# A change to a kernel

A Trainium2 kernel in Tile for eight cores. Each change is traced through the code before it is run; then its result is given, and at the end why.

## The inputs

From the reference program:

~~~python
D_MODEL = 1024
BATCH = 1
SEQ = 1024
DEPTH = 2
N_META = 16
D_MIX = 1024
FOURIER_HEADS = 4
FOURIER_HEAD_DIM = 64
D_FOURIER = FOURIER_HEADS * FOURIER_HEAD_DIM
POOL_WINDOWS = (2, 4, 8, 16)
N_POOL_GROUPS = 4
POOL_GROUP_DIM = 64
D_POOL = N_POOL_GROUPS * POOL_GROUP_DIM
MLA_HEADS = 4
QK_NOPE_DIM = 128
QK_ROPE_DIM = 64
V_HEAD_DIM = 128
D_ATTN = MLA_HEADS * V_HEAD_DIM
Q_LORA_RANK = 384
KV_LORA_RANK = 256
ROPE_THETA = 10000.0
QUERY_BLOCK = 128
NORM_EPS = 1e-6
IN_SIZES = (D_FOURIER, D_FOURIER, D_POOL, D_POOL, Q_LORA_RANK, KV_LORA_RANK, QK_ROPE_DIM, D_ATTN)
D_IN = 2 * D_FOURIER + 2 * D_POOL + Q_LORA_RANK + KV_LORA_RANK + QK_ROPE_DIM + D_ATTN
kernel_name = "hymba_fnet_pool_mla_encoder"
_drawn_inputs = setup_float32
def setup_float32(seed: int = 0) -> dict:
    key = jax.random.key(0)
    ks = jax.random.split(key, 13)
    f32 = jnp.float32
    nrm = lambda k, shape, fan: jax.random.normal(k, shape, f32) * (fan ** -0.5)
    return {
        "x": jax.random.normal(ks[0], (BATCH, SEQ, D_MODEL), f32),
        "meta_tokens": jax.random.normal(ks[1], (N_META, D_MODEL), f32),
        "norm_w": 1.0 + 0.02 * jax.random.normal(ks[2], (DEPTH, D_MODEL), f32),
        "w_in": nrm(ks[3], (DEPTH, D_MODEL, D_IN), D_MODEL),
        "fourier_w": nrm(ks[4], (DEPTH, FOURIER_HEADS, FOURIER_HEAD_DIM, FOURIER_HEAD_DIM), FOURIER_HEAD_DIM),
        "pool_w": nrm(ks[5], (DEPTH, N_POOL_GROUPS, POOL_GROUP_DIM, POOL_GROUP_DIM), POOL_GROUP_DIM),
        "pool_scale": 1.0 + 0.02 * jax.random.normal(ks[6], (DEPTH, D_POOL), f32),
        "q_norm_w": 1.0 + 0.02 * jax.random.normal(ks[7], (DEPTH, Q_LORA_RANK), f32),
        "w_uq": nrm(ks[8], (DEPTH, Q_LORA_RANK, MLA_HEADS * (QK_NOPE_DIM + QK_ROPE_DIM)), Q_LORA_RANK),
        "kv_norm_w": 1.0 + 0.02 * jax.random.normal(ks[9], (DEPTH, KV_LORA_RANK), f32),
        "w_ukv": nrm(ks[10], (DEPTH, KV_LORA_RANK, MLA_HEADS * (QK_NOPE_DIM + V_HEAD_DIM)), KV_LORA_RANK),
        "w_out": nrm(ks[11], (DEPTH, D_MIX, D_MODEL), D_MIX),
        "final_norm_w": 1.0 + 0.02 * jax.random.normal(ks[12], (D_MODEL,), f32),
    }
def setup_float32(seed=0):
    import zlib
    import numpy as np
    out = dict(_drawn_inputs(seed))
    spreads = {}
    factors = {'norm_w': 4.224,
     'pool_scale': 7.785,
     'q_norm_w': 8.0,
     'kv_norm_w': 8.0,
     'final_norm_w': 2.888}
    for name, (base, spread) in spreads.items():
        noise = np.random.default_rng([zlib.crc32(name.encode()), seed]).standard_normal(out[name].shape)
        drawn = base * np.exp(spread * noise) if base else spread * noise
        out[name] = __import__('jax').numpy.asarray(drawn.astype(out[name].dtype))
    for name, factor in factors.items():
        out[name] = (out[name] * factor).astype(out[name].dtype)
    return out
def setup_inputs():
    return {k: jnp.asarray(v).astype(jnp.bfloat16) for k, v in setup_float32(0).items()}
~~~

## The kernel

This version passes the check below.

~~~python
import numpy as np
import concourse.bass as bass
from concourse import mybir
F16 = mybir.dt.float16
F32 = mybir.dt.float32
BF = mybir.dt.bfloat16
AF = mybir.ActivationFunctionType
ALU = mybir.AluOpType
AX = mybir.AxisListType.X
G8 = [list(range(8))]
P = 128
NM = 16
N1 = 144
L = 1040
KD = 8
EPS = 1e-6
SCALE = 192.0 ** -0.5
OUT_S = 8.0
H_S = 1.0 / 16.0
MR = P - NM
GRP = [(0, 1, 2), (3, 4, 5), (6, 7)]
def input_shard_spec():
    return {"x": (None, ("core_a", "core_b", "hbm"), None)}
def _tables():
    pos = np.arange(L)
    tab = np.zeros((8, P, 9, 2, N1), np.float64)
    cs = np.zeros((8, P, N1), np.float64)
    band = np.zeros((8, P, 4, 3, N1), np.float64)
    inv = 1.0 / (10000.0 ** (np.arange(0, 64, 2) / 64.0))
    full = np.zeros((4, L, L))
    for g, w in enumerate((2, 4, 8, 16)):
        for t in range(L):
            lo, hi = max(0, t - w // 2), min(L, t + w // 2)
            full[g, lo:hi, t] += 1.0 / (hi - lo)
            full[g, t, t] -= 1.0
    for c in range(8):
        own = np.concatenate([NM + 128 * c + np.arange(128), np.arange(NM)])
        for r in range(9):
            rows = NM + 128 * r + np.arange(128) if r < 8 else np.arange(NM)
            ang = 2 * np.pi * ((rows[:, None] * own[None]) % L) / L
            lo = 0 if r < 8 else MR
            tab[c, lo:, r, 0] = np.cos(ang) / 32.0
            tab[c, lo:, r, 1] = np.sin(ang) / 32.0
        a = own[None].astype(np.float64) * inv[:, None]
        cs[c, 0:32] = np.cos(a)
        cs[c, 32:64] = np.cos(a)
        cs[c, 64:96] = -np.sin(a)
        cs[c, 96:128] = np.sin(a)
        edge = np.concatenate([NM + 128 * r + np.r_[0:8, 120:128] for r in range(8)])
        for g in range(4):
            sub = full[g][:, own]
            band[c, :, g, 0] = sub[NM + 128 * c: NM + 128 * c + 128]
            e = sub[edge].copy()
            e[16 * c: 16 * c + 16] = 0.0
            e[0:16, 128:] = sub[edge[0:16], 128:]
            band[c, :, g, 1] = e
            band[c, MR:, g, 2] = sub[:NM]
            if c == 0:
                band[c, :, g, 1][0:16, 128:] = 0.0
            else:
                band[c, :, g, 0][:, 128:] = 0.0
    c64 = 2 * np.pi * ((np.arange(64)[:, None] * np.arange(64)[None]) % 64) / 64
    misc = np.zeros((P, 5, P), np.float64)
    misc[:, 0] = np.eye(P)
    for b in range(2):
        misc[64 * b:64 * b + 64, 1, 64 * b:64 * b + 64] = np.cos(c64)
        misc[64 * b:64 * b + 64, 2, 64 * b:64 * b + 64] = np.sin(c64)
    ii = np.arange(P)
    misc[:, 3] = (ii[:, None] % 64) == (ii[None] % 64)
    misc[:, 4] = 1.0
    h = np.float16
    return (tab.reshape(8 * P, 9 * 2 * N1).astype(h), cs.reshape(8 * P, N1).astype(np.float32),
            band.reshape(8 * P, 4 * 3 * N1).astype(h), misc.reshape(P, 5 * P).astype(h))
def kernel(tc, ins, outs):
    nc = tc.nc
    tab_np, cs_np, band_np, misc_np = _tables()
    tab_d = nc.inline_tensor(tab_np, name="dft_tab")
    cs_d = nc.inline_tensor(cs_np, name="rope_tab")
    band_d = nc.inline_tensor(band_np, name="band_tab")
    misc_d = nc.inline_tensor(misc_np, name="misc_tab")
    from contextlib import ExitStack
    with ExitStack() as es:
        es.enter_context(tc.manual_schedule(engines={mybir.EngineType.PE, mybir.EngineType.SP}))
        Body(es, tc, ins, outs, tab_d, cs_d, band_d, misc_d).run()
class Body:
    def __init__(self, es, tc, ins, outs, tab_d, cs_d, band_d, misc_d):
        self.tc, self.nc, self.ins, self.outs = tc, tc.nc, ins, outs
        self.tab_d, self.cs_d, self.band_d, self.misc_d = tab_d, cs_d, band_d, misc_d
        self.cp = es.enter_context(tc.sbuf_pool(name="const", bufs=1))
        self.wp = es.enter_context(tc.sbuf_pool(name="work", bufs=1))
        self.ap = es.enter_context(tc.sbuf_pool(name="attn", bufs=2))
        self.pA = es.enter_context(tc.psum_pool(name="pA", bufs=2))
        self.pB = es.enter_context(tc.psum_pool(name="pB", bufs=4))
    def psA(self, shape, dt=F32, name="A"):
        return self.pA.tile(shape, dt, name=name, tag="A")
    def psB(self, shape, dt=F32, name="B"):
        return self.pB.tile(shape, dt, name=name, tag="B")
    def gated(self, gate, dma):
        if gate is not None:
            self.tc.add_manual_dep(
                dma.ins, gate.ins.name,
                mybir.DependencyInfo(mybir.DependencyClass.Sync, mybir.DependencyReason.DATA),
                reason="keep the gather ahead of this load on the DMA queues")
        return dma
    CH = [(1408, 1728), (1024, 1408), (0, 256), (512, 768), (1728, 2240), (256, 512), (768, 1024)]
    def load_chunk(self, l, i, gate=None):
        nc = self.nc
        a, b = self.CH[i]
        wi = self.ins["w_in"][l].rearrange("(k p) c -> p k c", p=P)
        t = self.cp.tile([P, KD, b - a], BF, name=f"w_in{l}_{a}", tag=f"w_in_{a}")
        self.w_in[l][(a, b)] = t
        self.gated(gate, nc.sync.dma_start(out=t[:], in_=wi[:, :, a:b]))
    def w(self, l, a, n=P):
        for (lo, hi), t in self.w_in[l].items():
            if lo <= a and a + n <= hi:
                return t[:, :, a - lo:a - lo + n]
    def load_early(self, l):
        nc, cp, ins = self.nc, self.cp, self.ins
        self.load_chunk(l, 0)
        t = cp.tile([P, 2, 4, 256], BF, name=f"w_ukv{l}")
        self.w_ukv.append(t)
        nc.sync.dma_start(out=t[:], in_=ins["w_ukv"][l].rearrange("(k p) (h c) -> p k h c", p=P, h=4))
        self.load_chunk(l, 1)
        t = cp.tile([P, 3, 4, 192], BF, name=f"w_uq{l}")
        self.w_uq.append(t)
        nc.sync.dma_start(out=t[:], in_=ins["w_uq"][l].rearrange("(k p) (h c) -> p k h c", p=P, h=4))
        self.load_chunk(l, 2)
        self.load_chunk(l, 3)
    def load_late(self, l, gate):
        nc, cp, ins = self.nc, self.cp, self.ins
        pid = self.pid
        if l == 0:
            self.gated(gate, nc.sync.dma_start(out=self.tab[:], in_=self.tab_d[bass.ds(pid * P, P), :].rearrange("p (r c) -> p r c", r=9)))
        for i in (4, 5, 6):
            self.load_chunk(l, i, gate)
        for b in range(2):
            for nm, t in (("fourier_w", self.fw_raw[l]), ("pool_w", self.pw_bd[l])):
                src = ins[nm][l].rearrange("(j b) c d -> b c j d", b=2)
                self.gated(gate, nc.sync.dma_start(out=t[64 * b:64 * b + 64, :, 64 * b:64 * b + 64], in_=src[b]))
        if l == 0:
            self.gated(gate, nc.sync.dma_start(out=self.band[:], in_=self.band_d[bass.ds(pid * P, P), :].rearrange("p (g r c) -> p g r c", g=4, r=3)))
        t = cp.tile([P, KD, 1024], BF, name=f"w_out{l}")
        self.w_out.append(t)
        wo = ins["w_out"][l].rearrange("(k p) c -> p k c", p=P)
        self.gated(gate, nc.sync.dma_start(out=t[:, 0:4], in_=wo[:, 0:4]))
        self.gated(gate, nc.sync.dma_start(out=t[:, 4:8], in_=wo[:, 4:8]))
    def run(self):
        tc, nc, cp, wp, ap, ins = self.tc, self.nc, self.cp, self.wp, self.ap, self.ins
        self.w_in = [{}, {}]
        self.w_ukv, self.w_uq, self.w_out = [], [], []
        self.fw_raw = [cp.tile([P, 2, P], BF, name=f"fw{l}") for l in range(2)]
        self.pw_bd = [cp.tile([P, 2, P], BF, name=f"pw{l}") for l in range(2)]
        x_sb = cp.tile([P, 1024], BF, name="x_sb")
        m_sb = cp.tile([P, 1024], BF, name="m_sb")
        vec = cp.tile([32, P], BF, name="vec")
        self.misc = misc = cp.tile([P, 5, P], F16, name="misc")
        self.cs = cs = cp.tile([P, N1], F32, name="cs")
        self.tab = cp.tile([P, 9, 2 * N1], F16, name="tab")
        self.band = cp.tile([P, 4, 3, N1], F16, name="band")
        ones_bf = self.ones_bf = cp.tile([P, P], BF, name="ones_bf")
        nc.vector.memset(ones_bf[:], 1.0)
        nc.vector.memset(m_sb[:], 0.0)
        eps1 = self.eps1 = cp.tile([P, 1], F32, name="eps1")
        nc.gpsimd.memset(eps1[:], EPS * H_S * H_S)
        eps2 = cp.tile([P, 1], F32, name="eps2")
        nc.gpsimd.memset(eps2[:], EPS / (OUT_S * OUT_S))
        pid0 = nc.scalar.partition_id()
        nc.sync.dma_start(out=x_sb[:], in_=ins["x"][0])
        nc.scalar.dma_start(out=misc[:], in_=self.misc_d[:, :].rearrange("p (a b) -> p a b", a=5))
        nc.scalar.dma_start(out=m_sb[MR:P], in_=ins["meta_tokens"][:, :])
        nc.scalar.dma_start(out=vec[0:16], in_=ins["norm_w"][:, :].rearrange("l (k p) -> (l k) p", p=P))
        nc.scalar.dma_start(out=vec[16:22], in_=ins["q_norm_w"][:, :].rearrange("l (k p) -> (l k) p", p=P))
        nc.scalar.dma_start(out=vec[22:26], in_=ins["kv_norm_w"][:, :].rearrange("l (k p) -> (l k) p", p=P))
        nc.scalar.dma_start(out=vec[26:30], in_=ins["pool_scale"][:, :].rearrange("l (k p) -> (l k) p", p=P))
        nc.scalar.preload_act_table_set("natural_log_exp_and_others")
        nc.scalar.dma_start(out=cs[:], in_=self.cs_d[bass.ds(pid0 * P, P), :])
        self.load_early(0)
        self.pid = nc.sync.partition_id()
        for l in range(2):
            nc.gpsimd.memset(self.fw_raw[l][:], 0.0)
            nc.gpsimd.memset(self.pw_bd[l][:], 0.0)
        def warm(n):
            wt = self.psA([P, P], name="warm")
            for i in range(n):
                nc.tensor.matmul(wt[:], ones_bf[:], ones_bf[:], start=True, stop=True)
        warm(24)
        ident = self.ident = misc[:, 0, :]
        self.dup64 = misc[:, 3, :]
        identb = self.identb = cp.tile([P, P], BF, name="identb")
        nc.vector.tensor_copy(identb[:], ident)
        self.ident_h = ident_h = cp.tile([P, P], F16, name="ident_h")
        nc.gpsimd.tensor_scalar(ident_h[:], ident, 1.0 / (H_S * OUT_S), None, op0=ALU.mult)
        self.zeros = cp.tile([P, P], F16, name="zeros")
        nc.gpsimd.memset(self.zeros[:], 0.0)
        self.Pr = [cp.tile([P, 9 * P], F16, name=f"Pr{i}") for i in range(3)]
        for t in self.Pr:
            nc.gpsimd.memset(t[:, 1024:1024 + MR], 0.0)
        self.qmz = cp.tile([P, 4, P], F16, name="qmz")
        nc.gpsimd.memset(self.qmz[:], 0.0)
        self.qrm = cp.tile([P, P], F16, name="qrm")
        nc.gpsimd.memset(self.qrm[:], 0.0)
        pxs = []
        for g, ds in enumerate(GRP):
            px = self.psB([P, len(ds), N1], name="px")
            for j, d in enumerate(ds):
                nc.tensor.matmul(px[:, j, 0:P], x_sb[:, d * P:(d + 1) * P], identb[:], start=True, stop=True)
                nc.tensor.matmul(px[:, j, P:N1], m_sb[:, d * P:(d + 1) * P], identb[:, MR:P], start=True, stop=True)
            pxs.append(px)
        pv = self.psB([P, 32], BF, name="pv")
        nc.tensor.transpose(pv[:, :30], vec[:30, :], identb[:30, :30])
        vcol = cp.tile([P, 32], F32, name="vcol")
        nc.vector.tensor_copy(vcol[:, :30], pv[:, :30])
        self.qnw = [vcol[:, 16:19], vcol[:, 19:22]]
        self.kvnw = [vcol[:, 22:24], vcol[:, 24:26]]
        self.psc = cp.tile([P, 4], F32, name="psc")
        nc.vector.tensor_scalar(self.psc[:], vcol[:, 26:30], 1.0 / OUT_S, None, op0=ALU.mult)
        self.nw = [vcol[:, 0:8], vcol[:, 8:16]]
        self.hT, self.xnT, self.sqx = [], [], []
        self.new_stream(0)
        for g, ds in enumerate(GRP):
            self.norm_group(0, pxs[g], ds)
        warm(24)
        self.mix = []
        self.layer(0)
        self.layer(1)
        pf = self.pf
        fs = cp.tile([P, 4], F32, name="fs")
        o_sb = cp.tile([P, 1024], BF, name="o_sb")
        nc.scalar.activation(o_sb[:], pf[:], AF.Square, scale=1.0 / 32.0, accum_out=fs[:, 0:1])
        nc.scalar.activation(fs[:, 1:2], fs[:, 0:1], AF.Ln, bias=eps2[:])
        nc.scalar.activation(fs[:, 2:3], fs[:, 1:2], AF.Exp, scale=-0.5)
        for half in range(2):
            sl = slice(half * 512, half * 512 + 512)
            nc.vector.scalar_tensor_tensor(o_sb[:, sl], pf[:, sl], fs[:, 2:3], self.fnw[:, sl], op0=ALU.mult, op1=ALU.mult)
        gO = self.w_out[0]
        with tc.collective(replica_groups=G8, shared_outs=[gO[:]], sems=1) as cc:
            inc = cc.remote_dma_broadcast_einops(gO[:], o_sb[:], remote_sem=cc.sems[0], repeat="R p f -> S p R f")
            cc.wait_inc(cc.sems[0], inc, acquire=[gO[:]])
        nc.sync.dma_start(out=self.outs[0][0].rearrange("(r p) c -> p r c", p=P), in_=gO[:])
    def new_stream(self, l):
        cp = self.cp
        self.hT.append(cp.tile([P, KD, N1], F16, name=f"hT{l}"))
        self.xnT.append(cp.tile([P, KD, N1], F16, name=f"xnT{l}", tag="xnT"))
        self.sqx.append(cp.tile([P, KD, N1], BF, name=f"sqx{l}", tag="sqx"))
    def norm_group(self, l, ps, ds):
        nc = self.nc
        h, x, sq = self.hT[l], self.xnT[l], self.sqx[l]
        sl = slice(ds[0], ds[-1] + 1)
        if l == 0:
            nc.vector.tensor_scalar(h[:, sl, :], ps, H_S, None, op0=ALU.mult)
        else:
            nc.vector.scalar_tensor_tensor(h[:, sl, :], ps, OUT_S * H_S, self.hT[0][:, sl, :], op0=ALU.mult, op1=ALU.add)
        for d in ds:
            if d % 3 == 2:
                nc.scalar.activation(x[:, d, :], h[:, d, :], AF.Copy, scale=self.nw[l][:, d:d + 1])
            else:
                nc.vector.tensor_scalar(x[:, d, :], h[:, d, :], self.nw[l][:, d:d + 1], None, op0=ALU.mult)
        nc.scalar.activation(sq[:, sl, :], h[:, sl, :], AF.Square)
    def layer(self, l):
        tc, nc, cp, wp, ap = self.tc, self.nc, self.cp, self.wp, self.ap
        NQ = N1 if l == 0 else P
        X = self.xnT[l]
        w_ukv, w_uq = self.w_ukv[l], self.w_uq[l]
        misc, cs, ident, ones_bf = self.misc, self.cs, self.ident, self.ones_bf
        psA, psB = self.psA, self.psB
        def proj(ps, lhs, n):
            for k in range(KD):
                nc.tensor.matmul(ps, lhs[:, k, :], X[:, k, :n], start=(k == 0), stop=(k == KD - 1))
        def rs(dst, src, tname):
            nc.scalar.activation(dst, src, AF.Ln)
            nc.scalar.activation(dst, dst, AF.Exp, scale=-0.5)
        sK = cp.tile([P, 5, P], F16, name=f"sK{l}")
        sV = cp.tile([P, 512], F16, name=f"sV{l}")
        sF = cp.tile([P, 288], F16, name=f"sF{l}")
        gK = cp.tile([P, 8, 640], F16, name=f"gK{l}", tag="gK")
        gV = cp.tile([P, 8, 512], F16, name=f"gV{l}", tag="gV")
        gF = cp.tile([P, 8, 288], F16, name=f"gF{l}", tag="gF")
        kM = wp.tile([P, 5, NM], F16, name="kM")
        mV = wp.tile([P, 512], F16, name="mV")
        wkr2 = wp.tile([P, KD, P], BF, name="wkr2")
        nc.vector.tensor_copy(wkr2[:, :, 0:64], self.w(l, 1664, 64))
        nc.vector.tensor_copy(wkr2[:, :, 64:96], self.w(l, 1696, 32))
        nc.vector.tensor_copy(wkr2[:, :, 96:128], self.w(l, 1664, 32))
        p0 = psB([P, 3, N1], name="p_kv")
        proj(p0[:, 0, :], self.w(l, 1408), N1)
        proj(p0[:, 1, :], self.w(l, 1536), N1)
        sq = wp.tile([P, 2, N1], BF, name="sq")
        nc.scalar.activation(sq[:], p0[:, 0:2, :], AF.Square)
        pms = psB([P, 2, N1], name="pms")
        for k in range(KD):
            nc.tensor.matmul(pms[:, 0, :], ones_bf[:], self.sqx[l][:, k, :], start=(k == 0), stop=(k == KD - 1))
        R1 = wp.tile([P, N1], F32, name="R1")
        we = wp.tile([P, N1], F32, name="we")
        nc.vector.tensor_scalar(we[:], pms[:, 0, :], EPS / 1024.0, EPS * EPS * H_S * H_S, op0=ALU.mult, op1=ALU.add)
        nc.scalar.activation(R1[:], pms[:, 0, :], AF.Ln, scale=1.0 / 1024.0, bias=self.eps1[:])
        nc.scalar.activation(R1[:], R1[:], AF.Exp, scale=-0.5)
        proj(p0[:, 2, :], wkr2[:], N1)
        for k in range(2):
            nc.tensor.matmul(pms[:, 1, :], ones_bf[:], sq[:, k, :], start=(k == 0), stop=(k == 1))
        Tk = wp.tile([P, N1], F32, name="Tk")
        nc.vector.scalar_tensor_tensor(Tk[:], pms[:, 1, :], 1.0 / 256.0, we[:], op0=ALU.mult, op1=ALU.add)
        rs(Tk[:], Tk[:], "tk")
        ckn = wp.tile([P, 2, N1], F16, name="ckn")
        for ct in range(2):
            nc.vector.scalar_tensor_tensor(ckn[:, ct, :], p0[:, ct, :], self.kvnw[l][:, ct:ct + 1], Tk[:], op0=ALU.mult, op1=ALU.mult)
        csR = wp.tile([P, N1], F32, name="csR")
        nc.vector.tensor_tensor(csR[:], cs[:], R1[:], op=ALU.mult)
        krp = wp.tile([P, N1], F16, name="krp")
        nc.vector.tensor_tensor(krp[:], p0[:, 2, :], csR[:], op=ALU.mult)
        pq3 = psB([P, 3, N1], name="p_q")
        for j in range(3):
            proj(pq3[:, j, :NQ], self.w(l, 1024 + j * P), NQ)
        sqq = wp.tile([P, 3, N1], BF, name="sqq")
        nc.scalar.activation(sqq[:, :, :NQ], pq3[:, :, :NQ], AF.Square)
        pk = [psB([P, 3, N1], name="pk0"), psB([P, 2, N1], name="pk1")]
        for h in range(4):
            o = pk[h // 3][:, h % 3, :]
            for ct in range(2):
                nc.tensor.matmul(o, w_ukv[:, ct, h, 0:128], ckn[:, ct, :], start=(ct == 0), stop=(ct == 1))
        nc.tensor.matmul(pk[1][:, 1, :], self.dup64, krp[:], start=True, stop=True)
        nc.vector.tensor_copy(sK[:, 0:3, :], pk[0][:, :, 0:P])
        nc.scalar.copy(sK[:, 3:5, :], pk[1][:, :, 0:P])
        nc.scalar.copy(kM[:, 0:3, :], pk[0][:, :, P:N1])
        nc.vector.tensor_copy(kM[:, 3:5, :], pk[1][:, :, P:N1])
        pvv = psA([P, 2, 512], name="pvv")
        for m in range(2):
            for ct in range(2):
                nc.tensor.matmul(pvv[:, m, :], ckn[:, ct, m * NM:m * NM + P], w_ukv[:, ct, :, 128:256], start=(ct == 0), stop=(ct == 1))
        nc.scalar.copy(sV[:], pvv[:, 0, :])
        nc.vector.tensor_copy(mV[:], pvv[:, 1, :])
        with tc.collective(replica_groups=G8, shared_outs=[gK[:], gV[:], gF[:]], sems=3) as cc:
            incs = [cc.remote_dma_broadcast_einops(gK[:], sK[:].rearrange("p a b -> p (a b)"), remote_sem=cc.sems[0], repeat="R p f -> S p R f")]
            incs.append(cc.remote_dma_broadcast_einops(gV[:], sV[:], remote_sem=cc.sems[1], repeat="R p f -> S p R f"))
            psq = psB([P, N1], name="psq")
            for k in range(3):
                nc.tensor.matmul(psq[:, :NQ], ones_bf[:], sqq[:, k, :NQ], start=(k == 0), stop=(k == 2))
            Tq = wp.tile([P, N1], F32, name="Tq")
            nc.vector.scalar_tensor_tensor(Tq[:, :NQ], psq[:, :NQ], 1.0 / 384.0, we[:, :NQ], op0=ALU.mult, op1=ALU.add)
            rs(Tq[:, :NQ], Tq[:, :NQ], "tq")
            cqn = wp.tile([P, 3, N1], F16, name="cqn")
            for k in range(3):
                nc.vector.scalar_tensor_tensor(cqn[:, k, :NQ], pq3[:, k, :NQ], self.qnw[l][:, k:k + 1], Tq[:, :NQ], op0=ALU.mult, op1=ALU.mult)
            wqr2 = wp.tile([P, 3, 4, P], BF, name="wqr2")
            nc.vector.tensor_copy(wqr2[:, :, :, 0:64], w_uq[:, :, :, 128:192])
            nc.vector.tensor_copy(wqr2[:, :, :, 64:96], w_uq[:, :, :, 160:192])
            nc.vector.tensor_copy(wqr2[:, :, :, 96:128], w_uq[:, :, :, 128:160])
            uT = wp.tile([P, 4, N1], F16, name="uT")
            pf_ = psB([P, 2, N1], name="p_f")
            proj(pf_[:, 0, :], self.w(l, 0), N1)
            proj(pf_[:, 1, :], self.w(l, 128), N1)
            R1b = R1[:, None, :].to_broadcast([P, 2, N1])
            nc.vector.tensor_tensor(uT[:, 0:2, :], pf_[:], R1b, op=ALU.mult)
            qn = wp.tile([P, 4, N1], F16, name="qn")
            qr = wp.tile([P, 4, N1], F16, name="qr")
            for hp in range(2):
                pq = psB([P, 2, N1], name="pq")
                pr = psB([P, 2, N1], name="pr")
                for hh in range(2):
                    h = hp * 2 + hh
                    for k in range(3):
                        nc.tensor.matmul(pq[:, hh, :NQ], w_uq[:, k, h, 0:128], cqn[:, k, :NQ], start=(k == 0), stop=(k == 2))
                for hh in range(2):
                    h = hp * 2 + hh
                    for k in range(3):
                        nc.tensor.matmul(pr[:, hh, :NQ], wqr2[:, k, h, :], cqn[:, k, :NQ], start=(k == 0), stop=(k == 2))
                nc.scalar.copy(qn[:, hp * 2:hp * 2 + 2, :NQ], pq[:, :, :NQ])
                nc.vector.tensor_tensor(qr[:, hp * 2:hp * 2 + 2, :NQ], pr[:, :, :NQ], cs[:, None, :NQ].to_broadcast([P, 2, NQ]), op=ALU.mult)
            if l == 0:
                qmz, qrm = self.qmz, self.qrm
                for h in range(4):
                    nc.gpsimd.tensor_copy(qmz[:, h, 32 * h:32 * h + NM], qn[:, h, P:N1])
                nc.gpsimd.tensor_copy(qrm[:].rearrange("p (h n) -> p h n", h=4)[:, :, 0:NM], qr[:, :, P:N1])
            pp_ = psB([P, 2, N1], name="p_p")
            proj(pp_[:, 0, :], self.w(l, 512), N1)
            proj(pp_[:, 1, :], self.w(l, 640), N1)
            nc.vector.tensor_tensor(uT[:, 2:4, :], pp_[:], R1b, op=ALU.mult)
            ptk = psB([P, 2, 2, P], F16, name="ptk")
            for m in range(2):
                for j in range(2):
                    nc.tensor.transpose(ptk[:, m, j, :], uT[:, j, m * NM:m * NM + P], ident)
            fM = wp.tile([P, 256], F16, name="fM")
            gate = nc.scalar.copy(sF[:, 0:256], ptk[:, 0].rearrange("p a b -> p (a b)"))
            nc.vector.tensor_copy(fM[:], ptk[:, 1].rearrange("p a b -> p (a b)"))
            ed = sF[:, 256:288].rearrange("p (a e) -> p a e", a=2)
            nc.gpsimd.tensor_copy(ed[:, :, 0:8], uT[:, 2:4, 0:8])
            nc.gpsimd.tensor_copy(ed[:, :, 8:16], uT[:, 2:4, 120:128])
            incs.append(cc.remote_dma_broadcast_einops(gF[:], sF[:], remote_sem=cc.sems[2], repeat="R p f -> S p R f"))
            cc.wait_inc(cc.sems[0], incs[0], acquire=[gK[:]])
            cc.wait_inc(cc.sems[1], incs[1], acquire=[gV[:]])
            cc.wait_inc(cc.sems[2], incs[2], acquire=[gF[:]])
        ptok = wp.tile([P, 3, 256], F16, name="ptok")
        pp2 = psB([P, 2, 2, P], F16, name="pp2")
        for m in range(2):
            for j in range(2):
                nc.tensor.transpose(pp2[:, m, j, :], uT[:, 2 + j, m * NM:m * NM + P], ident)
        nc.vector.tensor_copy(ptok[:, 0:2, :], pp2[:].rearrange("p m a b -> p m (a b)"))
        if l == 0:
            self.load_late(0, gate)
            self.load_early(1)
        w_out = self.w_out[l]
        gT = cp.tile([P, 8, N1], F16, name=f"gT{l}", tag="gT")
        mix = cp.tile([P, 8, N1], F16, name=f"mix{l}", tag="mix")
        gcols = [1728, 1856, 1984, 2112, 256, 384, 768, 896]
        def gates(grp):
            pg = psB([P, 3, N1], name="pg")
            n = len(grp)
            for j, gi in enumerate(grp):
                proj(pg[:, j, :NQ], self.w(l, gcols[gi]), NQ)
            sl = slice(grp[0], grp[-1] + 1)
            graw = ap.tile([P, 3, N1], F16, name="graw")
            gcl = ap.tile([P, 3, N1], F16, name="gcl")
            ge = ap.tile([P, 3, N1], F32, name="ge")
            nc.vector.tensor_tensor(graw[:, :n, :NQ], pg[:, :n, :NQ], R1[:, None, :NQ].to_broadcast([P, n, NQ]), op=ALU.mult)
            nc.vector.tensor_scalar(gcl[:, :n, :NQ], graw[:, :n, :NQ], -43.0, None, op0=ALU.max)
            nc.scalar.activation(ge[:, :n, :NQ], gcl[:, :n, :NQ], AF.Exp, scale=-1.0)
            nc.scalar.activation(ge[:, :n, :NQ], ge[:, :n, :NQ], AF.Ln, bias=1.0)
            nc.scalar.activation(gcl[:, :n, :NQ], ge[:, :n, :NQ], AF.Exp, scale=-1.0)
            nc.vector.tensor_tensor(gT[:, sl, :NQ], gcl[:, :n, :NQ], graw[:, :n, :NQ], op=ALU.mult)
        Zs = wp.tile([P, 2, 2, N1], F16, name="Zs")
        def fourier(ct):
            pz = psB([P, 2, N1], name="pz")
            for r in range(9):
                lhs = gF[:, r, ct * P:(ct + 1) * P] if r < 8 else fM[:, ct * P:(ct + 1) * P]
                rhs = self.tab[:, r, :].rearrange("p (a n) -> p a n", a=2)[:, :, :NQ]
                nc.tensor.matmul(pz[:, :, :NQ], lhs, rhs, start=(r == 0), stop=(r == 8))
            nc.vector.tensor_copy(Zs[:, ct, :, :NQ], pz[:, :, :NQ])
        def mixfp():
            nrm = 32.0 / np.sqrt(L * 64.0) / OUT_S
            fAB = wp.tile([P, 2, 2, P], F16, name="fAB")
            pab = psB([P, 2, 2, P], name="pab")
            for j in range(2):
                nc.tensor.matmul(pab[:, 0, j, :], misc[:, 1, :], self.fw_raw[l][:, j, :], start=True, stop=True)
                nc.tensor.matmul(pab[:, 1, j, :], misc[:, 2, :], self.fw_raw[l][:, j, :], start=True, stop=True)
            nc.scalar.activation(fAB[:, 0], pab[:, 0], AF.Copy, scale=float(nrm))
            nc.scalar.activation(fAB[:, 1], pab[:, 1], AF.Copy, scale=float(-nrm))
            edc = wp.tile([P, 2, 8, 16], F16, name="edc")
            nc.gpsimd.tensor_copy(edc[:], gF[:, :, 256:288].rearrange("p r (a e) -> p a r e", a=2))
            ped = psB([P, 256], F16, name="ped")
            for j in range(2):
                nc.tensor.transpose(ped[:, j * P:(j + 1) * P], edc[:, j].rearrange("p r e -> p (r e)"), ident)
            nc.vector.tensor_copy(ptok[:, 2, :], ped[:])
            py = psB([P, 2, N1], name="py")
            for ct in range(2):
                nc.tensor.matmul(py[:, ct, :NQ], fAB[:, 0, ct, :], Zs[:, ct, 0, :NQ], start=True, stop=False)
                nc.tensor.matmul(py[:, ct, :NQ], fAB[:, 1, ct, :], Zs[:, ct, 1, :NQ], start=False, stop=True)
            nc.vector.tensor_tensor(mix[:, 0:2, :NQ], py[:, :, :NQ], gT[:, 4:6, :NQ], op=ALU.mult)
            pls = wp.tile([P, 2, N1], F16, name="pls")
            for j in range(2):
                pp = psB([P, 2, N1], name="pp")
                for b in range(2):
                    g = 2 * j + b
                    for i, blk in enumerate((0, 2, 1)):
                        nc.tensor.matmul(pp[:, b, :NQ], ptok[:, i, j * P:(j + 1) * P], self.band[:, g, blk, :NQ], start=(i == 0), stop=(i == 2))
                for b in range(2):
                    sl = slice(64 * b, 64 * b + 64)
                    nc.scalar.copy(pls[sl, j, :NQ], pp[sl, b, :NQ])
            pyp = psB([P, 2, N1], name="pyp")
            for j in range(2):
                nc.tensor.matmul(pyp[:, j, :NQ], self.pw_bd[l][:, j, :], pls[:, j, :NQ], start=True, stop=True)
                nc.vector.scalar_tensor_tensor(mix[:, 2 + j, :NQ], pyp[:, j, :NQ], self.psc[:, 2 * l + j:2 * l + j + 1], gT[:, 6 + j, :NQ], op0=ALU.mult, op1=ALU.mult)
        tiles = [0, 1, 4, 2, 3] if l == 0 else [0, 1, 2, 3]
        nt = len(tiles)
        def qside(h):
            if h < 4:
                return [(qn[:, h, 0:P], h), (qr[:, h, 0:P], 4)]
            return [(self.qmz[:, hh, :], hh) for hh in range(4)] + [(self.qrm[:], 4)]
        psm = psB([P, 5, NM], name="psm")
        for h in tiles:
            q = qside(h)
            for c, (a, kk) in enumerate(q):
                nc.tensor.matmul(psm[:, h, :], a, kM[:, kk, :], start=(c == 0), stop=(c == len(q) - 1))
        Sm = wp.tile([P, 5, NM], F32, name="Sm")
        nc.vector.tensor_copy(Sm[:, 0:nt, :], psm[:, 0:nt, :])
        mM = wp.tile([P, 5], F32, name="mM")
        nc.vector.reduce_max(mM[:, 0:nt], Sm[:, 0:nt, :], axis=AX)
        PTs, Ss = {}, {}
        def score(i):
            h = tiles[i]
            q = qside(h)
            S = psA([P, 1024], name="S")
            for half in range(2):
                for c, (a, kk) in enumerate(q):
                    nc.tensor.matmul(S[:, half * 512:(half + 1) * 512], a, gK[:, half * 4:half * 4 + 4, kk * P:(kk + 1) * P], start=(c == 0), stop=(c == len(q) - 1))
            mx = ap.tile([P, 4], F32, name="mx")
            nc.vector.reduce_max(mx[:, 0:1], S[:, 0:512], axis=AX)
            nc.vector.tensor_scalar(mx[:, 1:2], mx[:, 0:1], mM[:, h:h + 1], None, op0=ALU.max)
            nc.vector.reduce_max(mx[:, 2:3], S[:, 512:1024], axis=AX)
            nc.vector.tensor_scalar(mx[:, 3:4], mx[:, 2:3], mx[:, 1:2], -SCALE, op0=ALU.max, op1=ALU.mult)
            Pr = self.Pr[i % 3]
            sm = ap.tile([P, 4], F32, name="sm")
            nc.scalar.activation(Pr[:, 0:1024], S[:], AF.Exp, bias=mx[:, 3:4], scale=SCALE, accum_out=sm[:, 1:2])
            nc.scalar.activation(Pr[:, 1024 + MR:], Sm[:, h, :], AF.Exp, bias=mx[:, 3:4], scale=SCALE, accum_out=sm[:, 0:1])
            nc.vector.tensor_tensor(sm[:, 2:3], sm[:, 0:1], sm[:, 1:2], op=ALU.add)
            nc.vector.reciprocal(sm[:, 3:4], sm[:, 2:3])
            nc.vector.tensor_scalar(Pr[:], Pr[:], sm[:, 3:4], None, op0=ALU.mult)
        def transp(i):
            Pr = self.Pr[i % 3]
            PT = PTs[i] = ap.tile([P, 9, P], F16, name="PT")
            pa = psB([P, 4, P], F16, name="pTa")
            pb = psB([P, 5, P], F16, name="pTb")
            for r in range(9):
                o = pa[:, r, :] if r < 4 else pb[:, r - 4, :]
                nc.tensor.transpose(o, Pr[:, r * P:(r + 1) * P], ident)
            nc.vector.tensor_copy(PT[:, 0:4, :], pa[:])
            nc.scalar.copy(PT[:, 4:9, :], pb[:])
        def pv_(i):
            h, PT = tiles[i], PTs[i]
            def vv(r, hh):
                return gV[:, r, hh * P:(hh + 1) * P] if r < 8 else mV[:, hh * P:(hh + 1) * P]
            if h < 4:
                po = psB([P, P], name="po")
                for r in range(9):
                    nc.tensor.matmul(po[:], vv(r, h), PT[:, r, :], start=(r == 0), stop=(r == 8))
                nc.vector.scalar_tensor_tensor(mix[:, 4 + h, 0:P], po[:], 1.0 / OUT_S, gT[:, h, 0:P], op0=ALU.mult, op1=ALU.mult)
            else:
                po = psB([P, 4, NM], name="pom")
                for hh in range(4):
                    for r in range(9):
                        nc.tensor.matmul(po[:, hh, :], vv(r, hh), PT[:, r, 32 * hh:32 * hh + NM], start=(r == 0), stop=(r == 8))
                nc.vector.scalar_tensor_tensor(mix[:, 4:8, P:N1], po[:], 1.0 / OUT_S, gT[:, 0:4, P:N1], op0=ALU.mult, op1=ALU.mult)
        if l == 0:
            def outproj(ks, last):
                if ks[0] == 0:
                    self.pho = psA([P, 2, 512], name="pho")
                    self.pho2 = psB([P, 2, N1], name="pho2")
                for g, ds in enumerate(GRP):
                    o = self.pho[:, g, 0:3 * N1].rearrange("p (a n) -> p a n", a=3) if g < 2 else self.pho2[:]
                    if ks[0] == 0:
                        nc.tensor.matmul(o, self.zeros[:], X[:, 0:len(ds), :], start=True, stop=False)
                    for j, d in enumerate(ds):
                        for k in ks:
                            nc.tensor.matmul(o[:, j, :], w_out[:, k, d * P:(d + 1) * P], mix[:, k, :], start=False, stop=(last and k == ks[-1] and j == len(ds) - 1))
                    if last:
                        self.norm_group(1, o, ds)
        else:
            def outproj(ks, last):
                if ks[0] == 0:
                    self.pf = psA([P, 1024], name="pfin")
                pf = self.pf
                for half in range(2):
                    sl = slice(half * 512, half * 512 + 512)
                    for k in ks:
                        nc.tensor.matmul(pf[:, sl], mix[:, k, 0:P], w_out[:, k, sl], start=(k == 0), stop=(last and k == ks[-1]))
                    if ks[0] == 0:
                        for dd in range(4):
                            d = half * 4 + dd
                            nc.tensor.matmul(pf[:, d * P:(d + 1) * P], self.hT[1][:, d, 0:P], self.ident_h[:], start=False, stop=False)
        F = [lambda: fourier(0), lambda: fourier(1), lambda: gates((0, 1, 2)), lambda: gates((3, 4, 5)), lambda: gates((6, 7)), mixfp]
        def fill(n=1):
            for _ in range(n):
                if F:
                    F.pop(0)()
        score(0)
        score(1)
        fill()
        transp(0)
        fill(2)
        pv_(0)
        for i in range(1, nt - 1):
            score(i + 1)
            transp(i)
            fill()
            pv_(i)
        fill(6)
        if l == 0:
            self.load_late(1, None)
            self.fnw = cp.tile([P, 1024], BF, name="fnw")
            nc.sync.dma_start(out=self.fnw[:], in_=self.ins["final_norm_w"][:].rearrange("(o d) -> o d", o=1).to_broadcast([P, 1024]))
            self.new_stream(1)
        outproj([0, 1, 2, 3] if l else [0, 1, 2, 3, 4, 5, 6], False)
        transp(nt - 1)
        if l:
            outproj([4, 5, 6], False)
        pv_(nt - 1)
        outproj([7], True)
~~~

## The check

Each version is built for the chip and then run in the instruction-level simulator with its race detector on. The run must end, and the outputs must be finite and agree with the reference within bounds. A version can fail by a data race, a semaphore race, a deadlock, NaN or inf, wrong values, a read of memory that it has not written, or a refusal by the build. The simulator fills memory that was never written with NaN and refuses most reads of bytes that still belong to an earlier tile. Tile gives a tile its slot at its first write; tiles of one tag take their slots in the order in which the code first writes them, while other ready work may be reordered; a deadlock over slots is found when the kernel is built.

## Change 1, to the kernel above

~~~diff
--- before.py
+++ after.py
@@ -80,7 +80,7 @@
     misc_d = nc.inline_tensor(misc_np, name="misc_tab")
     from contextlib import ExitStack
     with ExitStack() as es:
-        es.enter_context(tc.manual_schedule(engines={mybir.EngineType.PE, mybir.EngineType.SP}))
+        es.enter_context(tc.manual_schedule(engines={mybir.EngineType.PE, mybir.EngineType.SP, mybir.EngineType.DVE, mybir.EngineType.Activation}))
         Body(es, tc, ins, outs, tab_d, cs_d, band_d, misc_d).run()
 class Body:
     def __init__(self, es, tc, ins, outs, tab_d, cs_d, band_d, misc_d):
@@ -164,16 +164,16 @@
         nc.gpsimd.memset(eps1[:], EPS * H_S * H_S)
         eps2 = cp.tile([P, 1], F32, name="eps2")
         nc.gpsimd.memset(eps2[:], EPS / (OUT_S * OUT_S))
-        pid0 = nc.scalar.partition_id()
         nc.sync.dma_start(out=x_sb[:], in_=ins["x"][0])
-        nc.scalar.dma_start(out=misc[:], in_=self.misc_d[:, :].rearrange("p (a b) -> p a b", a=5))
-        nc.scalar.dma_start(out=m_sb[MR:P], in_=ins["meta_tokens"][:, :])
+        nc.sync.dma_start(out=misc[:], in_=self.misc_d[:, :].rearrange("p (a b) -> p a b", a=5))
+        nc.sync.dma_start(out=m_sb[MR:P], in_=ins["meta_tokens"][:, :])
         nc.scalar.dma_start(out=vec[0:16], in_=ins["norm_w"][:, :].rearrange("l (k p) -> (l k) p", p=P))
         nc.scalar.dma_start(out=vec[16:22], in_=ins["q_norm_w"][:, :].rearrange("l (k p) -> (l k) p", p=P))
         nc.scalar.dma_start(out=vec[22:26], in_=ins["kv_norm_w"][:, :].rearrange("l (k p) -> (l k) p", p=P))
         nc.scalar.dma_start(out=vec[26:30], in_=ins["pool_scale"][:, :].rearrange("l (k p) -> (l k) p", p=P))
+        pid0 = nc.scalar.partition_id()
+        nc.scalar.dma_start(out=cs[:], in_=self.cs_d[bass.ds(pid0 * P, P), :])
         nc.scalar.preload_act_table_set("natural_log_exp_and_others")
-        nc.scalar.dma_start(out=cs[:], in_=self.cs_d[bass.ds(pid0 * P, P), :])
         self.load_early(0)
         self.pid = nc.sync.partition_id()
         for l in range(2):
@@ -199,13 +199,6 @@
         nc.gpsimd.memset(self.qmz[:], 0.0)
         self.qrm = cp.tile([P, P], F16, name="qrm")
         nc.gpsimd.memset(self.qrm[:], 0.0)
-        pxs = []
-        for g, ds in enumerate(GRP):
-            px = self.psB([P, len(ds), N1], name="px")
-            for j, d in enumerate(ds):
-                nc.tensor.matmul(px[:, j, 0:P], x_sb[:, d * P:(d + 1) * P], identb[:], start=True, stop=True)
-                nc.tensor.matmul(px[:, j, P:N1], m_sb[:, d * P:(d + 1) * P], identb[:, MR:P], start=True, stop=True)
-            pxs.append(px)
         pv = self.psB([P, 32], BF, name="pv")
         nc.tensor.transpose(pv[:, :30], vec[:30, :], identb[:30, :30])
         vcol = cp.tile([P, 32], F32, name="vcol")
@@ -214,13 +207,30 @@
         self.kvnw = [vcol[:, 22:24], vcol[:, 24:26]]
         self.psc = cp.tile([P, 4], F32, name="psc")
         nc.vector.tensor_scalar(self.psc[:], vcol[:, 26:30], 1.0 / OUT_S, None, op0=ALU.mult)
-        self.nw = [vcol[:, 0:8], vcol[:, 8:16]]
+        nws = cp.tile([P, 8], F32, name="nws")
+        nc.vector.tensor_scalar(nws[:], vcol[:, 0:8], H_S, None, op0=ALU.mult)
+        self.nw = [nws, vcol[:, 8:16]]
+        pxs = []
+        for g, ds in enumerate(GRP):
+            px = self.psB([P, len(ds), N1], name="px")
+            for j, d in enumerate(ds):
+                nc.tensor.matmul(px[:, j, 0:P], x_sb[:, d * P:(d + 1) * P], identb[:], start=True, stop=True)
+                nc.tensor.matmul(px[:, j, P:N1], m_sb[:, d * P:(d + 1) * P], identb[:, MR:P], start=True, stop=True)
+            pxs.append(px)
         self.hT, self.xnT, self.sqx = [], [], []
         self.new_stream(0)
         for g, ds in enumerate(GRP):
-            self.norm_group(0, pxs[g], ds)
+            for j, d in enumerate(ds):
+                if d % 2:
+                    nc.scalar.activation(self.xnT[0][:, d, :], pxs[g][:, j, :], AF.Copy, scale=nws[:, d:d + 1])
+                else:
+                    nc.vector.tensor_scalar(self.xnT[0][:, d, :], pxs[g][:, j, :], nws[:, d:d + 1], None, op0=ALU.mult)
+        for g, ds in enumerate(GRP):
+            sl = slice(ds[0], ds[-1] + 1)
+            nc.scalar.activation(self.sqx[0][:, sl, :], pxs[g][:], AF.Square, scale=H_S)
+            nc.vector.tensor_scalar(self.hT[0][:, sl, :], pxs[g][:], H_S, None, op0=ALU.mult)
         warm(24)
-        self.mix = []
+        self.pxs = pxs
         self.layer(0)
         self.layer(1)
         pf = self.pf
@@ -246,16 +256,26 @@
         nc = self.nc
         h, x, sq = self.hT[l], self.xnT[l], self.sqx[l]
         sl = slice(ds[0], ds[-1] + 1)
-        if l == 0:
-            nc.vector.tensor_scalar(h[:, sl, :], ps, H_S, None, op0=ALU.mult)
-        else:
-            nc.vector.scalar_tensor_tensor(h[:, sl, :], ps, OUT_S * H_S, self.hT[0][:, sl, :], op0=ALU.mult, op1=ALU.add)
+        nc.vector.scalar_tensor_tensor(h[:, sl, :], ps, OUT_S * H_S, self.hT[0][:, sl, :], op0=ALU.mult, op1=ALU.add)
         for d in ds:
             if d % 3 == 2:
                 nc.scalar.activation(x[:, d, :], h[:, d, :], AF.Copy, scale=self.nw[l][:, d:d + 1])
             else:
                 nc.vector.tensor_scalar(x[:, d, :], h[:, d, :], self.nw[l][:, d:d + 1], None, op0=ALU.mult)
         nc.scalar.activation(sq[:, sl, :], h[:, sl, :], AF.Square)
+    def prep_kr(self, l, eng):
+        t = self.wp.tile([P, KD, P], BF, name=f"wkr2{l}")
+        eng.tensor_copy(t[:, :, 0:64], self.w(l, 1664, 64))
+        eng.tensor_copy(t[:, :, 64:96], self.w(l, 1696, 32))
+        eng.tensor_copy(t[:, :, 96:128], self.w(l, 1664, 32))
+        return t
+    def prep_qr(self, l, eng):
+        t = self.wp.tile([P, 3, 4, P], BF, name=f"wqr2{l}")
+        w = self.w_uq[l]
+        eng.tensor_copy(t[:, :, :, 0:64], w[:, :, :, 128:192])
+        eng.tensor_copy(t[:, :, :, 64:96], w[:, :, :, 160:192])
+        eng.tensor_copy(t[:, :, :, 96:128], w[:, :, :, 128:160])
+        return t
     def layer(self, l):
         tc, nc, cp, wp, ap = self.tc, self.nc, self.cp, self.wp, self.ap
         NQ = N1 if l == 0 else P
@@ -277,41 +297,58 @@
         gF = cp.tile([P, 8, 288], F16, name=f"gF{l}", tag="gF")
         kM = wp.tile([P, 5, NM], F16, name="kM")
         mV = wp.tile([P, 512], F16, name="mV")
-        wkr2 = wp.tile([P, KD, P], BF, name="wkr2")
-        nc.vector.tensor_copy(wkr2[:, :, 0:64], self.w(l, 1664, 64))
-        nc.vector.tensor_copy(wkr2[:, :, 64:96], self.w(l, 1696, 32))
-        nc.vector.tensor_copy(wkr2[:, :, 96:128], self.w(l, 1664, 32))
+        wkr2 = self.prep_kr(l, nc.vector) if l == 0 else self.wkr2
         p0 = psB([P, 3, N1], name="p_kv")
-        proj(p0[:, 0, :], self.w(l, 1408), N1)
-        proj(p0[:, 1, :], self.w(l, 1536), N1)
+        pq3 = psB([P, 3, N1], name="p_q")
+        lk = [self.w(l, 1408), self.w(l, 1536), wkr2]
+        lq = [self.w(l, 1024 + j * P) for j in range(3)]
+        if l == 0:
+            for j in range(2):
+                proj(p0[:, j, :], lk[j], N1)
+        else:
+            for t in (p0, pq3):
+                nc.tensor.matmul(t[:], self.zeros[:], self.hT[0][:, 0:3, :], start=True, stop=False)
+            for k in range(KD):
+                for j in range(3):
+                    nc.tensor.matmul(p0[:, j, :], lk[j][:, k, :], X[:, k, :], start=False, stop=(k == KD - 1 and j == 2))
+                for j in range(3):
+                    nc.tensor.matmul(pq3[:, j, :NQ], lq[j][:, k, :], X[:, k, :NQ], start=False, stop=(k == KD - 1 and j == 2))
         sq = wp.tile([P, 2, N1], BF, name="sq")
         nc.scalar.activation(sq[:], p0[:, 0:2, :], AF.Square)
         pms = psB([P, 2, N1], name="pms")
+        if l:
+            for k in range(2):
+                nc.tensor.matmul(pms[:, 1, :], ones_bf[:], sq[:, k, :], start=(k == 0), stop=(k == 1))
         for k in range(KD):
             nc.tensor.matmul(pms[:, 0, :], ones_bf[:], self.sqx[l][:, k, :], start=(k == 0), stop=(k == KD - 1))
+        if l == 0:
+            proj(p0[:, 2, :], wkr2[:], N1)
+            for k in range(2):
+                nc.tensor.matmul(pms[:, 1, :], ones_bf[:], sq[:, k, :], start=(k == 0), stop=(k == 1))
         R1 = wp.tile([P, N1], F32, name="R1")
         we = wp.tile([P, N1], F32, name="we")
+        Tk = wp.tile([P, N1], F32, name="Tk")
         nc.vector.tensor_scalar(we[:], pms[:, 0, :], EPS / 1024.0, EPS * EPS * H_S * H_S, op0=ALU.mult, op1=ALU.add)
+        nc.vector.scalar_tensor_tensor(Tk[:], pms[:, 1, :], 1.0 / 256.0, we[:], op0=ALU.mult, op1=ALU.add)
         nc.scalar.activation(R1[:], pms[:, 0, :], AF.Ln, scale=1.0 / 1024.0, bias=self.eps1[:])
+        nc.scalar.activation(Tk[:], Tk[:], AF.Ln)
         nc.scalar.activation(R1[:], R1[:], AF.Exp, scale=-0.5)
-        proj(p0[:, 2, :], wkr2[:], N1)
-        for k in range(2):
-            nc.tensor.matmul(pms[:, 1, :], ones_bf[:], sq[:, k, :], start=(k == 0), stop=(k == 1))
-        Tk = wp.tile([P, N1], F32, name="Tk")
-        nc.vector.scalar_tensor_tensor(Tk[:], pms[:, 1, :], 1.0 / 256.0, we[:], op0=ALU.mult, op1=ALU.add)
-        rs(Tk[:], Tk[:], "tk")
+        nc.scalar.activation(Tk[:], Tk[:], AF.Exp, scale=-0.5)
+        csR = wp.tile([P, N1], F32, name="csR")
+        nc.vector.tensor_tensor(csR[:], cs[:], R1[:], op=ALU.mult)
         ckn = wp.tile([P, 2, N1], F16, name="ckn")
         for ct in range(2):
             nc.vector.scalar_tensor_tensor(ckn[:, ct, :], p0[:, ct, :], self.kvnw[l][:, ct:ct + 1], Tk[:], op0=ALU.mult, op1=ALU.mult)
-        csR = wp.tile([P, N1], F32, name="csR")
-        nc.vector.tensor_tensor(csR[:], cs[:], R1[:], op=ALU.mult)
         krp = wp.tile([P, N1], F16, name="krp")
         nc.vector.tensor_tensor(krp[:], p0[:, 2, :], csR[:], op=ALU.mult)
-        pq3 = psB([P, 3, N1], name="p_q")
-        for j in range(3):
-            proj(pq3[:, j, :NQ], self.w(l, 1024 + j * P), NQ)
+        if l == 0:
+            for j in range(3):
+                proj(pq3[:, j, :NQ], lq[j], NQ)
         sqq = wp.tile([P, 3, N1], BF, name="sqq")
         nc.scalar.activation(sqq[:, :, :NQ], pq3[:, :, :NQ], AF.Square)
+        psq = psB([P, N1], name="psq")
+        for k in range(3):
+            nc.tensor.matmul(psq[:, :NQ], ones_bf[:], sqq[:, k, :NQ], start=(k == 0), stop=(k == 2))
         pk = [psB([P, 3, N1], name="pk0"), psB([P, 2, N1], name="pk1")]
         for h in range(4):
             o = pk[h // 3][:, h % 3, :]
@@ -331,19 +368,13 @@
         with tc.collective(replica_groups=G8, shared_outs=[gK[:], gV[:], gF[:]], sems=3) as cc:
             incs = [cc.remote_dma_broadcast_einops(gK[:], sK[:].rearrange("p a b -> p (a b)"), remote_sem=cc.sems[0], repeat="R p f -> S p R f")]
             incs.append(cc.remote_dma_broadcast_einops(gV[:], sV[:], remote_sem=cc.sems[1], repeat="R p f -> S p R f"))
-            psq = psB([P, N1], name="psq")
-            for k in range(3):
-                nc.tensor.matmul(psq[:, :NQ], ones_bf[:], sqq[:, k, :NQ], start=(k == 0), stop=(k == 2))
             Tq = wp.tile([P, N1], F32, name="Tq")
             nc.vector.scalar_tensor_tensor(Tq[:, :NQ], psq[:, :NQ], 1.0 / 384.0, we[:, :NQ], op0=ALU.mult, op1=ALU.add)
             rs(Tq[:, :NQ], Tq[:, :NQ], "tq")
             cqn = wp.tile([P, 3, N1], F16, name="cqn")
             for k in range(3):
                 nc.vector.scalar_tensor_tensor(cqn[:, k, :NQ], pq3[:, k, :NQ], self.qnw[l][:, k:k + 1], Tq[:, :NQ], op0=ALU.mult, op1=ALU.mult)
-            wqr2 = wp.tile([P, 3, 4, P], BF, name="wqr2")
-            nc.vector.tensor_copy(wqr2[:, :, :, 0:64], w_uq[:, :, :, 128:192])
-            nc.vector.tensor_copy(wqr2[:, :, :, 64:96], w_uq[:, :, :, 160:192])
-            nc.vector.tensor_copy(wqr2[:, :, :, 96:128], w_uq[:, :, :, 128:160])
+            wqr2 = self.prep_qr(l, nc.vector) if l == 0 else self.wqr2
             uT = wp.tile([P, 4, N1], F16, name="uT")
             pf_ = psB([P, 2, N1], name="p_f")
             proj(pf_[:, 0, :], self.w(l, 0), N1)
@@ -401,7 +432,12 @@
         gT = cp.tile([P, 8, N1], F16, name=f"gT{l}", tag="gT")
         mix = cp.tile([P, 8, N1], F16, name=f"mix{l}", tag="mix")
         gcols = [1728, 1856, 1984, 2112, 256, 384, 768, 896]
+        late = []
+        def flush():
+            while late:
+                late.pop(0)()
         def gates(grp):
+            flush()
             pg = psB([P, 3, N1], name="pg")
             n = len(grp)
             for j, gi in enumerate(grp):
@@ -415,7 +451,7 @@
             nc.scalar.activation(ge[:, :n, :NQ], gcl[:, :n, :NQ], AF.Exp, scale=-1.0)
             nc.scalar.activation(ge[:, :n, :NQ], ge[:, :n, :NQ], AF.Ln, bias=1.0)
             nc.scalar.activation(gcl[:, :n, :NQ], ge[:, :n, :NQ], AF.Exp, scale=-1.0)
-            nc.vector.tensor_tensor(gT[:, sl, :NQ], gcl[:, :n, :NQ], graw[:, :n, :NQ], op=ALU.mult)
+            late.append(lambda: nc.vector.tensor_tensor(gT[:, sl, :NQ], gcl[:, :n, :NQ], graw[:, :n, :NQ], op=ALU.mult))
         Zs = wp.tile([P, 2, 2, N1], F16, name="Zs")
         def fourier(ct):
             pz = psB([P, 2, N1], name="pz")
@@ -473,7 +509,7 @@
         nc.vector.tensor_copy(Sm[:, 0:nt, :], psm[:, 0:nt, :])
         mM = wp.tile([P, 5], F32, name="mM")
         nc.vector.reduce_max(mM[:, 0:nt], Sm[:, 0:nt, :], axis=AX)
-        PTs, Ss = {}, {}
+        PTs, sms = {}, {}
         def score(i):
             h = tiles[i]
             q = qside(h)
@@ -490,6 +526,9 @@
             sm = ap.tile([P, 4], F32, name="sm")
             nc.scalar.activation(Pr[:, 0:1024], S[:], AF.Exp, bias=mx[:, 3:4], scale=SCALE, accum_out=sm[:, 1:2])
             nc.scalar.activation(Pr[:, 1024 + MR:], Sm[:, h, :], AF.Exp, bias=mx[:, 3:4], scale=SCALE, accum_out=sm[:, 0:1])
+            sms[i] = sm
+        def norm(i):
+            sm, Pr = sms[i], self.Pr[i % 3]
             nc.vector.tensor_tensor(sm[:, 2:3], sm[:, 0:1], sm[:, 1:2], op=ALU.add)
             nc.vector.reciprocal(sm[:, 3:4], sm[:, 2:3])
             nc.vector.tensor_scalar(Pr[:], Pr[:], sm[:, 3:4], None, op0=ALU.mult)
@@ -502,7 +541,7 @@
                 o = pa[:, r, :] if r < 4 else pb[:, r - 4, :]
                 nc.tensor.transpose(o, Pr[:, r * P:(r + 1) * P], ident)
             nc.vector.tensor_copy(PT[:, 0:4, :], pa[:])
-            nc.scalar.copy(PT[:, 4:9, :], pb[:])
+            nc.vector.tensor_copy(PT[:, 4:9, :], pb[:])
         def pv_(i):
             h, PT = tiles[i], PTs[i]
             def vv(r, hh):
@@ -546,6 +585,8 @@
                             d = half * 4 + dd
                             nc.tensor.matmul(pf[:, d * P:(d + 1) * P], self.hT[1][:, d, 0:P], self.ident_h[:], start=False, stop=False)
         F = [lambda: fourier(0), lambda: fourier(1), lambda: gates((0, 1, 2)), lambda: gates((3, 4, 5)), lambda: gates((6, 7)), mixfp]
+        if l:
+            F = F[2:5] + F[0:2] + F[5:]
         def fill(n=1):
             for _ in range(n):
                 if F:
@@ -553,16 +594,25 @@
         score(0)
         score(1)
         fill()
+        norm(0)
         transp(0)
-        fill(2)
+        fill()
+        norm(1)
+        fill()
+        flush()
         pv_(0)
         for i in range(1, nt - 1):
             score(i + 1)
             transp(i)
             fill()
+            norm(i + 1)
+            flush()
             pv_(i)
         fill(6)
-        if l == 0:
+        flush()
+        if l == 0:
+            self.wkr2 = self.prep_kr(1, nc.gpsimd)
+            self.wqr2 = self.prep_qr(1, nc.gpsimd)
             self.load_late(1, None)
             self.fnw = cp.tile([P, 1024], BF, name="fnw")
             nc.sync.dma_start(out=self.fnw[:], in_=self.ins["final_norm_w"][:].rearrange("(o d) -> o d", o=1).to_broadcast([P, 1024]))
~~~

### Trace

1. The hunks, in order.
 - Schedule: DVE and Activation join PE and SP in `manual_schedule`.
 - Loads: `misc` and `m_sb` move to the SP queue; `pid0` and `cs` move.
 - Start of `run`: the `px` matmuls move after `pv`, new tile `nws`, and `xnT`, `sqx` and `hT` come straight from `px`.
 - `norm_group` loses its layer 0 branch. `prep_kr` and `prep_qr` are new, with names `wkr2{l}` and `wqr2{l}`.
 - Layer head: layer 1 interleaves `p0` and `pq3` after a zero matmul; the order in `pms` changes; `psq` moves up.
 - `gates` defers its last multiply in `late`.
 - `score` splits off `norm(i)`, and the `PT[:, 4:9]` copy goes to DVE.
 - `F` is reordered in layer 1, the driver loop changes, and layer 1 preparations go on gpsimd.

2. Schedule. Can four in-order engines lock? Each data dependency points to an earlier line, so only a slot could close a cycle: a first write that needs a tile whose last reader stands later. The pools are therefore run by hand below.

3. Tag "B", four slots, layer 0. First writes: `pv`, `px0`, `px1`, `px2`, `p0`, `pms`, `pq3`, `psq`, `pk0`, `pk1`, `p_f`. The `pq3` tile() call is early, but its slot comes at its first write, after `pms`. `p0` takes the slot of `pv`, read by `vcol`. `pms`, `pq3` and `psq` take the `px` slots, whose readers (`xnT`, `sqx`, `hT`) all stand before `layer(0)`. At `pk1` the tiles with later readers are `pq3` (`cqn`), `psq` (`Tq`) and `pk0`, so `pk1` is the fourth. `p0` was last read by `krp` and `pms` by `Tk` and R1's `Ln`, both earlier. At `p_f`, `pk0` and `pk1` have been copied out, and `Tq` and `cqn` are earlier lines. No cycle.

4. Tag "B" later. During filling, `pz`, `pg`, `pTa`, `pTb` and `po` are each read directly after being filled. `late` holds only `gcl` and `graw`, which are SBUF. At the layer 0 tail, `pho2` plus `pTa`, `pTb` and `po` make four. Layer 1 first writes `p0`, `pq3`, `pms`, `psq`; `pk0` and `pk1` take the slots of `p0` and `pms`, whose readers are earlier. Tag "A": S of `score(2)` replaces S of `score(0)`, already read by its `Exp`. `pho` is read by `norm_group` before `pvv`. The slots always come free.

5. Pool "attn", two slots. `sm` now lives until `norm`: writes 0, 1, then `norm(0)`, `norm(1)`, then `score(2)`, `norm(2)`, `score(3)`. At most two are live. `gates` begins with `flush()`, so one `graw`/`gcl` pair at most is pending. The lambda closes over locals of its own `gates` call, so `sl` and `n` do not slide.

6. Is every `norm` before its `transp`? Layer 0, nt=5: `norm(0)`, `transp(0)`, `norm(1)`; i=1: `score(2)`, `transp(1)`, `norm(2)`; i=3: `score(4)`, `transp(3)`, `norm(4)`; last `transp(4)`. Layer 1, nt=4: i=2 gives `norm(3)` before `transp(3)`. `Pr[i % 3]`: `score(3)` writes Pr[0] after `transp(0)` read it. The order holds.

7. Is `gT` written before it is read? Layer 0: third fill is gates(0,1,2), flush, `pv_(0)` reads gT[0]. i=1: gates(3,4,5), flush, gT[1]. i=2: gates(6,7), flush; tile 4 reads gT[0:4]. i=3: `mixfp` reads gT[4:8], flushed one trip earlier. Layer 1: three gates groups before `pv_(0)`, `fourier` at i=1 and i=2, `mixfp` at `fill(6)` with `Zs` full. Every read is covered.

8. Layer 1 zero matmul: `nc.tensor.matmul(t[:], self.zeros[:], self.hT[0][:, 0:3, :], start=True, stop=False)`. The output is 432 fp32 columns, 1728 bytes, within one bank, and rhs is 3×144. Does interleaving three columns groups lose partial sums? The PSUM page of the Trainium skill has a `first_mm` matmul clear the bits of the whole bank and set those it writes; the later ones all have start=False and add onto zero. `p0` and `pq3` lie in different banks. `hT[0]` is finite and has its own name, still held for `norm_group(1)`. No sum is cleared.

9. `pms` in layer 1: slice 1 completes, then slice 0 starts and clears bits over the bank. Per the same page only bits go, not data, and slice 1 gets no further matmul. `Tk` reads good values.

10. `px` banks are read by DVE for even d and ACT for odd d. The Trainium skill's PSUM page makes read against read in one bank and quadrant a collision. Does anything order them? Tile serialises same-bank accesses by two engines within a tensor, and each `px` is one tensor. Manual scheduling fixes the order; the printed code leaves semaphores to Tile, as it does for PE. Closed.

11. Start values: `nws = vcol[:, 0:8] * H_S`, so xnT = x·nw/16, the old h·nw. Square with scale=H_S gives h². `hT` gets x/16. `self.nw[0]` is used nowhere else; `norm_group` is now called only with l=1. The m_sb DMA on SP follows the DVE memset of the same tile, a tracked overlap. `cs` and `pid0` stay on the scalar queue.

12. Layer 1 preparations: `self.w(1, 1664, 64)` and `w_uq[1]` are filled by `load_early(1)`, called earlier in layer 0. The gpsimd operands are SBUF bf16, legal. `wkr21` and `wqr21` are own tiles, read only in layer 1. Chunk tags of layer 0 are released by earlier readers; `load_late(1, None)` follows the gates of layer 0.

13. Space: growth is 2048 + 3072 + 32 bytes. The tiles sum to roughly 193 KiB per partition against about 208 usable, a margin far above 5 KiB.

14. Removed names: `Ss` and `self.mix` have no reader; `rs` still serves `Tq`. The `xnT` tag: xnT1 is first written in `outproj([7], True)`, after the last read of xnT0 in the zero matmul with `ks[0] == 0`.

15. Weighing. Nothing certain or possible was found on any schedule. The riskiest new access is the interleaved accumulation in `p0` and `pq3`, closed by the single start=True zero matmul over the full tile; next is the in-order slot chain at `pk1`, closed by the reads in `ckn` and `krp` before it. The forecast is a pass.

Verdict before the run: it passes the check (chance of passing: 86 in 100).

### Result

The version passed the check.

## Why change 1 passed

A near version deadlocked:

~~~text
concourse.bass_interp.DeadlockException: Deadlock detected!
Tile graw_1422 (needed by I-1425, InstTensorTensor from kernel.py::448) is waiting for a slot of tag 'graw' (without tag= or offset=, a tile's tag is its name) of pool 'attn' (bufs=2); all of that tag's slots are held by graw_1344, graw_1394.
Tile pz_1471 (needed by I-1472, InstMatmult from kernel.py::460) is waiting for a slot of tag 'B' of pool 'pB' (bufs=4); all of that tag's slots are held by pTa_1458, pTb_1459, pg_1405, po_1433.
If the tiles on a line above must be live at the same time, raise bufs= for their tag or give some of them another tag.
[cut]
~~~

From that version to this one:

~~~diff
--- before.py
+++ after.py
@@ -438,4 +438,5 @@
                 late.pop(0)()
         def gates(grp):
+            flush()
             pg = psB([P, 3, N1], name="pg")
             n = len(grp)
~~~

The easiest place to break was the deferred multiply. `graw` and `gcl` come from pool "attn" with `bufs=2`, and the multiply that last reads them now waits in `late`.

In layer 1 `F = F[2:5] + F[0:2] + F[5:]` puts three gates groups first. The driver fills once, runs `transp(0)`, fills, runs `norm(1)`, fills, and only then reaches its own `flush()`. Without the line in `gates`, two multiplies are still pending when the third group first writes `graw`. That write is a DVE `tensor_tensor`, and the pending multiplies come later on the same manually scheduled engine, so neither slot can come free. The near version's message says this: graw_1422 waits while graw_1344 and graw_1394 hold both slots.

The second line of the message is likely fallout: pg_1405 cannot be read by the stuck `graw` write, and pTa_1458, pTb_1459 and po_1433 are read by DVE instructions behind it.

In the passing version `flush()` opens `gates`, so the first multiply is issued before the second group's `graw`, and the second before the third's. In layer 0 a driver `flush()` already stands between successive groups, so the line decides layer 1. The rule, slots taken at first write in code order, is given with the check; the message shows the wait.

The trace in hindsight. The forecast was right. Step 5 decided it: "`gates` begins with `flush()`, so one `graw`/`gcl` pair at most is pending"; step 7 placed three gates groups before `pv_(0)` in layer 1. The two together cover the near version's deadlock, though step 15 named other accesses as riskiest.

Step 8 is false where it says `hT[0]` is "still held for `norm_group(1)`": the `norm_group(1, o, ds)` calls run in layer 0's `outproj([7], True)`, before the zero matmul. What keeps the bytes is its own name `hT0` in a `bufs=1` pool.

The sum in step 13 recounts to about 192.6 KiB, as stated.

The result settles the slot and accumulation doubts for the simulator. A run on the chip, including the shared `px` banks, is not run.

To carry over. When the last reader of a rotating tile is deferred on an in-order engine, count how many deferrals can pile up under each reordering of the work, and check that a flush precedes the first write that needs the slot.
